# A change to a kernel

A Trainium2 kernel in raw Bass. Each change is traced through the code before it is run; then its result is given, and at the end why.

## The inputs

From the reference program:

~~~python
D_MODEL = 1024
BATCH = 1
SEQ = 256
DEPTH = 2
ATTN_WIDTH = D_MODEL // 2
HEAD_DIM = 64
N_ATTN_HEADS = ATTN_WIDTH // HEAD_DIM
DILATED_PATTERNS = ((128, 1), (512, 4), (2048, 16))
REL_BUCKETS = 32
REL_MAX_DISTANCE = 1024
SSM_WIDTH = D_MODEL - ATTN_WIDTH
SSM_GROUP = 16
SSM_GROUPS = SSM_WIDTH // SSM_GROUP
SSM_STATE = 64
STEP_MIN = 1e-3
STEP_MAX = 1e-1
PEER_HEADS = 8
PEER_KEYS = 128
PEER_EXPERTS = PEER_KEYS * PEER_KEYS
PEER_QUERY_DIM = 128
PEER_TOPK = 16
PEER_CHUNK = 128
EPS = 1e-6
NEG_INF = -1e30
kernel_name = "hybrid_dilated_attn_s5_peer_encoder"
_drawn_inputs = setup_inputs
def setup_inputs(seed: int = 0) -> dict:
    key = jax.random.key(seed)
    ks = jax.random.split(key, 24)
    f32 = jnp.float32
    def nrm(k, shape, scale):
        return jax.random.normal(k, shape, f32) * scale
    mix_in = 3 * ATTN_WIDTH + SSM_WIDTH
    ssm_shape = (DEPTH, 2, SSM_GROUPS, SSM_STATE)
    return {
        "x": nrm(ks[0], (BATCH, SEQ, D_MODEL), 1.0),
        "w_in": nrm(ks[1], (DEPTH, D_MODEL, mix_in), D_MODEL ** -0.5),
        "w_out": nrm(ks[2], (DEPTH, D_MODEL, D_MODEL), D_MODEL ** -0.5),
        "rel_bias": nrm(ks[3], (REL_BUCKETS, N_ATTN_HEADS), 0.5),
        "g_attn": 1.0 + nrm(ks[4], (DEPTH, ATTN_WIDTH), 0.05),
        "g_ssm": 1.0 + nrm(ks[5], (DEPTH, SSM_WIDTH), 0.05),
        "norm_mix": 1.0 + nrm(ks[6], (DEPTH, D_MODEL), 0.05),
        "norm_ffn": 1.0 + nrm(ks[7], (DEPTH, D_MODEL), 0.05),
        "lam_re": -0.5 + nrm(ks[8], ssm_shape, 0.01),
        "lam_im": math.pi * jnp.arange(SSM_STATE, dtype=f32) + nrm(ks[9], ssm_shape, 0.01),
        "log_step": jax.random.uniform(ks[10], (DEPTH, 2, SSM_GROUPS), f32,
                                       minval=math.log(STEP_MIN), maxval=math.log(STEP_MAX)),
        "b_re": nrm(ks[11], (DEPTH, 2, SSM_GROUPS, SSM_STATE, SSM_GROUP), (2 * SSM_GROUP) ** -0.5),
        "b_im": nrm(ks[12], (DEPTH, 2, SSM_GROUPS, SSM_STATE, SSM_GROUP), (2 * SSM_GROUP) ** -0.5),
        "c_re": nrm(ks[13], (DEPTH, 2, SSM_GROUPS, SSM_GROUP, SSM_STATE), (2 * SSM_STATE) ** -0.5),
        "c_im": nrm(ks[14], (DEPTH, 2, SSM_GROUPS, SSM_GROUP, SSM_STATE), (2 * SSM_STATE) ** -0.5),
        "d_skip": nrm(ks[15], (DEPTH, SSM_WIDTH), 1.0),
        "w_glu": nrm(ks[16], (DEPTH, SSM_WIDTH, 2 * SSM_WIDTH), SSM_WIDTH ** -0.5),
        "w_query": nrm(ks[17], (DEPTH, D_MODEL, PEER_HEADS * PEER_QUERY_DIM), D_MODEL ** -0.5),
        "sub_keys": nrm(ks[18], (DEPTH, 2, PEER_HEADS, PEER_KEYS, PEER_QUERY_DIM // 2),
                         (PEER_QUERY_DIM // 2) ** -0.5),
        "expert_u": nrm(ks[19], (DEPTH, PEER_EXPERTS, D_MODEL), D_MODEL ** -0.5),
        "expert_v": nrm(ks[20], (DEPTH, PEER_EXPERTS, D_MODEL), PEER_HEADS ** -0.5),
        "norm_final": 1.0 + nrm(ks[21], (D_MODEL,), 0.05),
    }
def setup_inputs(seed=0):
    import zlib
    import numpy as np
    out = dict(_drawn_inputs(seed))
    spreads = {}
    factors = {}
    for name, (base, spread) in spreads.items():
        noise = np.random.default_rng([zlib.crc32(name.encode()), seed]).standard_normal(out[name].shape)
        drawn = base * np.exp(spread * noise) if base else spread * noise
        out[name] = __import__('jax').numpy.asarray(drawn.astype(out[name].dtype))
    for name, factor in factors.items():
        out[name] = (out[name] * factor).astype(out[name].dtype)
    return out
~~~

## The kernel

This version passes the check below. Parts that the changes do not touch are left out, as marked.

~~~python
import concourse.bass as bass
from concourse import mybir
from contextlib import ExitStack
F32 = mybir.dt.float32
F32R = mybir.dt.float32r
U32 = mybir.dt.uint32
ALU = mybir.AluOpType
ACT = mybir.ActivationFunctionType
AX = mybir.AxisListType
P = 128
D = 1024
S = 256
DEPTH = 2
AW = 512
HD = 64
NH = 8
NQ = 4
DC = D // P
TT = S // P
NT = 8
PAIRS = NT // 2
PH = 8
PK = 128
TOPK = 16
EPS = 1e-6
ROUND = 12582912.0
GRID14 = 768.0
TWO_PI_A = 6.28125
TWO_PI_B = 0.0019353071795864769
INV_TWO_PI = 0.15915494309189535
TWO_PI_BELOW = 6.28318501
HALF_PI = 1.5707963267948966
LOWEST = -3.0e38
NCONST = 3 * P + 32
TOEP = 2 * S
HEAD_UPS = 6
EARLY = HEAD_UPS * PH
AHEAD = 8
HOT = 4
SLOTS = 6
BATCHES = 4
N_BATCH = S // HOT
EARLY_LD = EARLY // 4
U_LD = EARLY // 4 + (PK - EARLY) // 2
# ... lines 45 to 50 stand in the diff
def second_count(t):
    return sum((u % 8 in BY_DVE) == (t % 8 in BY_DVE) for u in range(t + 1))
SECONDS = (second_count(N_BATCH - 1), N_BATCH - second_count(N_BATCH - 1))
V_LD = EARLY_LD + (PK - EARLY) // 2
WIDE_AT = EARLY + AHEAD
WIDE = PK - WIDE_AT
WIDE_AHEAD = 4
assert HOT * BATCHES * PK == 2 * D
assert EARLY % 8 == 0 and AHEAD == 2 * WIDE_AHEAD and (WIDE - WIDE_AHEAD) % 4 == 0
def encoder(nc, x, w_in, w_out, w_glu, w_query, keys, expert_u, expert_v, rel_bias, gains,
            norm_final, ssm_par, ssm_b, ssm_c, consts, bucket_rows, out):
    ctx = ExitStack()
    with ctx:
        def sb(name, shape, dt=F32):
            return ctx.enter_context(nc.sbuf_tensor(name, shape, dt))
        def sem(name):
            return ctx.enter_context(nc.semaphore(name))
        cst = sb("cst", [P, NCONST])
        ident, antiident, iota = cst[:, 0:P], cst[:, P:2 * P], cst[:, 2 * P:3 * P]
        steps_ab = cst[:, 3 * P:3 * P + 32]
        iota16 = cst[:, 2 * P:2 * P + TOPK]
        gain = sb("gain", [P, 28])
        g_mix, g_ffn, g_cat, d_skip = gain[:, 0:8], gain[:, 8:16], gain[:, 16:24], gain[:, 24:28]
        tiny = sb("tiny", [P, 4])
        eps_c, half_pi_c, one_c = tiny[:, 0:1], tiny[:, 1:2], tiny[:, 2:3]
        apart = sb("apart", [P, HOT, PK])
        fence = sb("fence", [P, 5])
        side = sb("side", [P, 3 * 2 * NT * 32])
        sel_T = side[:, 0:3 * S].rearrange("p (k t) -> p k t", k=3)
        h_hl = sb("h_hl", [P, 2, DC, S], F32R)
        u_hl = [sb(f"u_hl{i}", [P, 2, DC, P], F32R) for i in range(2)]
        v_hl = [sb(f"v_hl{i}", [P, 2, D], F32R) for i in range(2)]
        w_hl = [sb(f"w_hl{i}", [P, 2, S], F32R) for i in range(2)]
        u_raw = [sb(f"u_raw{i}", [P, DC, P]) for i in range(2)]
        v_raw_all = sb("v_raw", [P, 2 * D])
        v_raw = [v_raw_all[:, i * D:(i + 1) * D] for i in range(2)]
        u_all = v_raw_all[:, :].rearrange("p (q r t) -> p q r t", q=NQ, r=2)
        act_w = sb("act_w", [P, 2, S])
        hot1 = [v_raw[b // 2][:, b % 2 * HOT * PK:(b % 2 + 1) * HOT * PK].rearrange("p (j n) -> p j n", j=HOT)
                for b in range(BATCHES)]
        hot1_pair = [v_raw[i].rearrange("p (j n) -> p j n", j=2 * HOT) for i in range(2)]
        hot2 = [rows.rearrange("p r t -> p (r t)").rearrange("p (j n) -> p j n", j=HOT)
                for rows in (w_hl[0][:, :, :], w_hl[1][:, :, :], act_w[:, :, :])]
        hot2.append(side[:, 3 * S:3 * S + HOT * PK].rearrange("p (j n) -> p j n", j=HOT))
        early_hl = [u_hl[0][:, :, :, :], u_hl[1][:, :, :, :]] + [
            v_hl[i][:, :, :].rearrange("p r (k n) -> p r k n", k=DC) for i in range(2)]
        iota_ps_cols = slice(S, S + PK)
        h_raw = v_hl[1][:, :, :].rearrange("p r n -> p (r n)").bitcast(F32).rearrange("p (k t) -> p k t", k=DC)
        early_raw = [u_raw[i][:, :, :].rearrange("p k n -> p (k n)") for i in range(2)] + v_raw
        arena = sb("arena", [P, PK * S])
        gates = arena[:, :].rearrange("p (c t) -> p c t", t=S)
        at = [0]
        def take(words):
            at[0] += words
            assert at[0] <= PK * S
            return arena[:, at[0] - words:at[0]]
# ... lines 107 to 163 left out
        assert big + DC * D + TT * D >= EARLY * S
# ... lines 165 to 201 left out
        ps = ctx.enter_context(nc.psum_tensor("ps", [P, 8, 512], F32))
# ... lines 203 to 285 left out
        s_gates = sem("s_gates")
        s_u_ld = [sem(f"s_u_ld{i}") for i in range(2)]
        s_v_ld = [sem(f"s_v_ld{i}") for i in range(2)]
        s_vu_ld = [sem(f"s_vu_ld{i}") for i in range(2)]
        s_uv_ld = [sem(f"s_uv_ld{i}") for i in range(2)]
        s_u_hi = sem("s_u_hi")
        s_v_hi = sem("s_v_hi")
        s_u_lo = sem("s_u_lo")
        s_v_lo = sem("s_v_lo")
        s_u_mm = sem("s_u_mm")
# ... lines 296 to 310 left out
        def _(sp):
# ... lines 312 to 353 left out
            def layer(l, more):
                sp.wait_ge(s_layer, 1 + l)
                with sp.Fori(0, NQ - 1) as q:
# ... lines 357 to 377 left out
                def first_u(k):
                    sp.dma_start(early_raw[k], expert_u[bass.ds(l * PK + k, 1), :, :]
# ... lines 380 to 398 left out
                def next_v(c, s):
                    sp.wait_ge(s_v_lo, l * PK + c - 1)
                    load_v(l, c, v_raw[s], s_v_ld[s])
                def early_v(c, k):
                    load_v(l, c, early_raw[k], s_vu_ld[k] if k < 2 else s_v_ld[k - 2])
                def early_u(c, k):
                    sp.dma_start(early_raw[k], expert_u[bass.ds(l * PK + c, 1), :, :]
# ... lines 406 to 414 left out
                with sp.Fori(0, PH // 2 - 1) as hp:
# ... lines 416 to 419 left out
                for c in range(EARLY, EARLY + FREE_AHEAD + 2):
                    sp.wait_ge(s_u_lo, l * SPLIT + c - (3 if c < EARLY + 2 else 1))
                    load_u(l, c, c % 2)
                    if c == EARLY + 1:
                        sp.wait_ge(s_u_mm, 2 + l * PK + EARLY)
                        sp.dma_start(h_raw, hT).then_inc(s_hraw, 16)
                for c in range(EARLY + FREE_AHEAD + 2, EARLY + AHEAD):
                    sp.wait_ge(s_u_mm, 2 + l * PK + c - 1)
                    load_u(l, c, c % 2)
                for s in range(2):
                    sp.wait_ge(s_u_mm, 2 + l * PK + EARLY + AHEAD - 1 + s)
                    early_v(s, s)
                sp.wait_ge(s_hot_free, 4 + (l + 1) * N_BATCH)
                early_v(2, 2)
                early_v(3, 3)
                with sp.Fori(0, EARLY // 4 - 1) as i:
                    for k in range(4):
                        sp.wait_ge(s_v_lo, l * PK + i * 4 + k + 1)
                        early_v(i * 4 + k + 4, k)
                for s in range(2):
                    sp.wait_ge(s_v_lo, l * PK + EARLY - 3 + s)
                    load_u(l, EARLY + AHEAD + s, s)
                for s in range(2):
                    next_v(EARLY + s, s)
                sp.wait_ge(s_wt, l * PK + PAR_READ)
                load_par(l + 1 if more else l)
                for j in range(8):
                    next_v(EARLY + j + 2, j % 2)
                    if j % 2:
                        next_u(WIDE_AT + 2 + j // 2, j // 2 % 2)
                    if j == 0:
                        sp.wait_ge(s_wt, l * PK + EARLY)
# ... lines 452 to 463 left out
                with sp.Fori(0, (WIDE - WIDE_AHEAD - 2) // 2 - 1) as i:
# ... lines 465 to 471 left out
            with sp.Fori(0, DEPTH - 1) as l:
# ... lines 473 to 480 left out
        def _(pe):
# ... lines 482 to 495 left out
            with pe.Fori(0, DEPTH) as l:
# ... lines 497 to 696 left out
                def up(c, hl, bank, o):
# ... lines 698 to 703 left out
                    m.then_inc(s_u_mm, 1)
                def up_wide(c, hl, bank):
# ... lines 706 to 715 left out
                    high(DC - 1).then_inc(s_u_mm, 1)
# ... lines 717 to 719 left out
                def raw_chunk(n):
                    j, k = divmod(n, DC)
                    j += FREE_AHEAD
                    if k == 0:
                        pe.wait_ge(s_u_ld[j % 2], 16 * (l * U_LD + EARLY_LD + j // 2 + 1))
                        if j == FREE_AHEAD:
                            pe.wait_ge(s_hraw, 16 * (l + 1))
                        if j == 4:
                            pe.wait_ge(s_gelu, 2 + l * PK + EARLY)
# ... lines 729 to 731 left out
                    if k == DC - 1:
                        m.then_inc(s_u_mm, 1)
                def up_ahead(c, j, hl):
                    up(c, hl, AHEAD_BANK[j], AHEAD_HALF[j] * S)
                def down(c, s, first=False, last=False):
                    n = l * PK + c
                    pe.wait_ge(s_v_lo, n + 1)
                    pe.wait_ge(s_wt, n + 1)
                    terms = ((0, 0), (0, 1), (1, 0))
                    for a in range(TT):
                        for j, (wp, vp) in enumerate(terms):
                            for half in range(2):
                                m = pe.matmul(ps[:, 2 * a + half, :], w_hl[s][:, wp, a * P:(a + 1) * P],
                                              v_hl[s][:, vp, half * 512:(half + 1) * 512],
                                              start=(first and j == 0), stop=(last and j == 2))
                    m.then_inc(s_v_mm, 1)
                def query(h, s, nth):
                    pe.wait_ge(s_wq[s], 32 * (l * (PH // 2) + nth + 1))
                    for k in range(DC):
                        m = pe.matmul(ps[:, 6, 0:S], wq_slot[s][:, k, :], hT[:, k, :],
                                      start=(k == 0), stop=(k == DC - 1))
                    m.then_inc(s_q, 1)
                def head_scores(h, s):
                    ih = l * PH + h
                    pe.wait_ge(s_qh, ih + 1)
                    pe.wait_ge(s_sc_sb, 1 + ih)
                    for half in range(2):
                        for a in range(TT):
                            m = pe.matmul(ps[:, half, a * PK:(a + 1) * PK],
                                          qh[half * 64:half * 64 + 64, a * P:(a + 1) * P],
                                          key_slot[half * 64:half * 64 + 64, s, :], start=True, stop=True)
                    m.then_inc(s_sc, 1)
                def head(h, s, following, nth):
                    for j in range(HEAD_UPS):
                        up_early(h * HEAD_UPS + j, (s * HEAD_UPS + j) % 4)
                        if following and j == 2:
                            query(h + 1, 1 - s, nth)
                        if following and j == 4:
                            head_scores(h + 1, 1 - s)
                first_query(1)
                pe.wait_ge(s_hlo, TT * (l + 1))
                head_scores(0, 0)
                with pe.Fori(0, PH // 2 - 1) as hp:
                    head(hp * 2, 0, True, hp)
                    head(hp * 2 + 1, 1, True, hp + 1)
                head(PH - 2, 0, True, PH // 2 - 1)
                head(PH - 1, 1, False, 0)
                up_ahead(EARLY, 0, early_hl[0])
                up_ahead(EARLY + 1, 1, early_hl[1])
                pe.wait_ge(s_sel, l + 1)
                for k in range(3):
                    for a in range(TT):
                        m = pe.transpose(ps[:, 2 + k // 2, (k % 2) * S + a * P:(k % 2) * S + (a + 1) * P],
                                         sel[:, k, a, :, :].rearrange("p h j -> p (h j)"), ident)
                m.then_inc(s_seltr, 1)
                up_ahead(EARLY + 2, 2, early_hl[2])
                pe.wait_ge(s_selT, l + 1)
                for chunk in range(CHUNKS_FIRST):
                    raw_chunk(chunk)
                chunk = CHUNKS_FIRST
                for t in range(N_BATCH):
                    b, batch = t % BATCHES, l * N_BATCH + t
                    pe.wait_ge(s_gates, batch + 2)
                    pe.wait_ge(s_gated, batch + 1)
                    by = 0 if t % 8 in BY_DVE else 1
                    pe.wait_ge(s_hot2[by], l * SECONDS[by] + second_count(t))
                    for j in range(HOT):
                        m = pe.matmul(ps[:, t % GATE_BANKS, j * P:(j + 1) * P], hot2[t % BATCHES][:, j, :].bitcast(F32),
                                      hot1[b][:, j, :], start=True, stop=True)
                    m.then_inc(s_hot_free, 1)
                    if t % 3 < 2 and chunk < RAW * DC:
                        raw_chunk(chunk)
                        chunk += 1
                assert chunk == RAW * DC
                down(0, 0, first=True)
                down(1, 1)
                with pe.Fori(0, EARLY // 2 - 1) as i:
                    for s in range(2):
                        down(i * 2 + s + 2, s)
                for j in range(AHEAD):
                    c = EARLY + j
                    down(c, j % 2)
                    if j % 2:
                        pe.wait_ge(s_gelu, 2 + l * PK + c + 1)
                        up_wide(WIDE_AT + j // 2, early_hl[j // 2 % 2], AHEAD_BANK[j])
                with pe.Fori(0, (WIDE - WIDE_AHEAD) // 4) as i:
                    for j in range(4):
                        c = i * 4 + j + WIDE_AT
                        down(c, j % 2)
                        pe.wait_ge(s_pre_late, l * WIDE + i * 4 + j + 1)
                        up_wide(c + WIDE_AHEAD, early_hl[j % 2], AHEAD_BANK[2 * j])
                for c in range(PK - WIDE_AHEAD, PK):
                    down(c, c % 2, last=(c == PK - 1))
        @block.scalar
        def _(act):
            AHEAD_BANK = (6, 6, 7, 7, 4, 4, 5, 5)
            AHEAD_HALF = (0, 1, 0, 1, 0, 1, 0, 1)
            def fenced(func=ACT.Copy):
                act.activation(fence[0:1, 0:1], fence[0:1, 1:2], func)
            def table_of(func):
                act.drain()
                act.activation(fence[0:1, 0:1], fence[0:1, 1:2], func)
            def step_sizes(l):
                act.wait_ge(s_par, 16 * (l + 1))
                act.activation(sm[:, 0, :], par[:, 2, :], ACT.Exp).then_inc(s_p1, 1)
            def step_powers(l):
                act.wait_ge(s_p2, l + 1)
                act.activation(sm[:, 3, :], sm[:, 2, :], ACT.Exp)
                act.activation(sm[:, 9, :], sm[:, 7, :], ACT.Sin, scale=TWO_PI_BELOW)
                act.activation(sm[:, 8, :], sm[:, 7, :], ACT.Abs)
                act.drain()
                act.activation(sm[:, 10, :], sm[:, 8, :], ACT.Sin, scale=-TWO_PI_BELOW, bias=half_pi_c)\
                    .then_inc(s_p3, 1)
            act.wait_ge(s_memset, 1)
            step_sizes(0)
            step_powers(0)
            act.wait_ge(s_toep_mm, 1)
            act.activation(toep_sb, ps[0:NH, 0, :], ACT.Copy).then_inc(s_toep_sb, 1)
            act.wait_ge(s_toep_sb, 1)
            act.dma_start(toep_d.ap(), toep_sb).then_inc(s_toep_d, 16)
            def squares(src, n, j, scratch):
                return act.activation(scratch[:, 0:n], src, ACT.Square, accum_out=stat[:, j:j + 1])
            with act.Fori(0, DEPTH) as l:
                table_of(ACT.Sqrt)
                for a in range(TT):
                    act.wait_ge(s_xsum, l * TT + a + 1)
                    act.wait_ge(s_xin, 16 * (a + 1))
                    squares(xs[:, a, :], D, a, turn_f)
                    act.drain()
                    act.activation(stat[:, 2 + a:3 + a], stat[:, a:a + 1], ACT.Sqrt, bias=eps_c,
                                   scale=1.0 / D).then_inc(s_rms, 1)
                table_of(ACT.Sin)
# ... lines 864 to 871 left out
                def copy_u(q):
# ... lines 873 to 875 left out
                    for r, src in enumerate((ps[:, 1, S:2 * S], ps[:, 1, S:2 * S][:, ::-1])):
                        m = act.activation(u_all[:, q, r, :], src, ACT.Copy)
                    m.then_inc(s_u_sb, 1)
                def copy_qk(q):
                    act.wait_ge(s_proj, 3 + 3 * (l * NQ + q) + 2)
                    act.activation(qT, ps[:, 1, 0:S], ACT.Copy, scale=HD ** -0.5)
                    act.activation(kT, ps[:, 1, S:2 * S], ACT.Copy).then_inc(s_qk_sb, 1)
                def copy_v(q):
                    act.wait_ge(s_proj, 3 + 3 * (l * NQ + q) + 3)
                    act.wait_ge(s_pv, 1 + l * NQ + q)
                    act.activation(v_sb, ps[:, 1, 0:S].rearrange("p (a n) -> p a n", a=TT), ACT.Copy)\
# ... lines 887 to 894 left out
                def copy_probs(q, head):
                    act.wait_ge(s_ptr, 1 + (l * NQ + q) * 2 + head + 1)
                    act.activation(pT, ps[:, SCORE_BANK[head], :].rearrange("p (s a n) -> p s a n", s=2, a=TT), ACT.Copy)\
# ... lines 898 to 948 left out
                def high_u(c, s, nth):
                    act.wait_ge(s_u_ld[s], 16 * (l * U_LD + nth + 1))
                    act.wait_ge(s_u_mm, 2 + l * PK + c - 1)
                    act.activation(u_hl[s][:, 0, :, :], u_raw[s][:, :, :], ACT.Copy).then_inc(s_u_hi, 1)
                def high_early(c, k, nth, free=True):
                    if k < 2:
                        act.wait_ge(s_u_ld[k], 16 * (l * U_LD + nth + 1))
                    else:
                        act.wait_ge(s_uv_ld[k - 2], 16 * (l * EARLY_LD + nth + 1))
                    if free:
                        act.wait_ge(s_u_mm, 2 + l * PK + c - 3)
                    act.activation(early_hl[k][:, 0, :, :], early_raw[k].rearrange("p (k n) -> p k n", k=DC),
                                   ACT.Copy).then_inc(s_u_hi, 1)
                def high_ahead(j):
                    act.wait_ge(s_u_ld[j % 2], 16 * (l * U_LD + EARLY_LD + j // 2 + 1))
                    act.wait_ge(s_u_mm, 2 + l * PK + EARLY + j - 3)
                    act.activation(early_hl[j % 4][:, 0, :, :], u_raw[j % 2][:, :, :], ACT.Copy).then_inc(s_u_hi, 1)
                act.wait_ge(s_u_mm, 2 + l * PK)
                high_early(0, 0, 0, False)
                high_early(1, 1, 0, False)
                table_of(ACT.Sqrt)
                for a in range(TT):
                    act.wait_ge(s_x1, TT * l + a + 1)
                    squares(xs[:, a, :], D, a, probs_f)
                    act.drain()
                    act.activation(stat[:, 2 + a:3 + a], stat[:, a:a + 1], ACT.Sqrt, bias=eps_c,
                                   scale=1.0 / D).then_inc(s_rms, 1)
                    act.wait_ge(s_hT, (2 * l + 1) * 4 + 2 * a + 2)
                    act.activation(h_hl[:, 0, :, a * P:(a + 1) * P], hT[:, :, a * P:(a + 1) * P], ACT.Copy)\
                        .then_inc(s_hhi, 1)
                def high_v(c, s, raw, signal, nth):
                    act.wait_ge(signal, 16 * nth)
                    act.wait_ge(s_v_mm, 2 + l * PK + c - 1)
                    act.activation(v_hl[s][:, 0, :], raw, ACT.Copy).then_inc(s_v_hi, 1)
                def gelu_early(c, s):
                    act.drain()
                    act.wait_ge(s_u_mm, 2 + l * PK + c + 1)
                    fenced(ACT.Gelu)
                    act.activation(gates[:, bass.ds(c, 1), :].rearrange("p o t -> p (o t)"), ps[:, 4 + s, 0:S],
                                   ACT.Gelu).then_inc(s_gelu, 1)
                def gelu(c, j):
                    n = l * PK + c
                    if j % 2 == 0:
                        act.wait_ge(s_u_mm, 2 + n + 2)
                    act.wait_ge(s_wt, n - 1)
                    o = AHEAD_HALF[j] * S
                    act.activation(act_w[:, j % 2, :], ps[:, AHEAD_BANK[j], o:o + S], ACT.Gelu).then_inc(s_gelu, 1)
                def copy_q(h, bank=6):
                    act.wait_ge(s_q, l * PH + h + 1)
                    act.activation(qh, ps[:, bank, 0:S], ACT.Copy).then_inc(s_qh, 1)
                def copy_scores(h):
                    ih = l * PH + h
                    act.wait_ge(s_sc, 1 + ih + 1)
                    act.wait_ge(s_sc_used, 1 + ih)
                    act.activation(sc, ps[:, 0:2, 0:S].rearrange("p b (a n) -> p b a n", a=TT), ACT.Copy)\
                        .then_inc(s_sc_sb, 1)
                def head(h, s, following, nth, last=False):
                    for j in range(HEAD_UPS):
                        c, k = h * HEAD_UPS + j, s * HEAD_UPS + j
                        if not last or j < HEAD_UPS - 3:
                            high_early(c + 3, (k + 3) % 4, nth + (k + 3) // 4)
                        else:
                            high_ahead(j - HEAD_UPS + 3)
                        gelu_early(c, j % 2)
                        if following and j == 2:
                            copy_q(h + 1)
                        if following and j == 4:
                            copy_scores(h + 1)
                copy_q(0, 1)
                copy_scores(0)
                act.wait_ge(s_spill, 16 * (l + 1))
                high_early(2, 2, 0, False)
                with act.Fori(0, PH // 2 - 1) as hp:
                    head(hp * 2, 0, True, hp * 3)
                    head(hp * 2 + 1, 1, True, hp * 3)
                head(PH - 2, 0, True, 3 * PH // 2 - 3)
# ... lines 1025 to 1032 stand in the diff
                    if t > 1:
                        act.wait_ge(s_hot2[1], l * SECONDS[1] + second_count(t) - 1)
                    for j in range(HOT):
                        o = t * HOT + j
                        m = act.activation(apart[:, j, :], iota, ACT.Square, scale=-1.0, bias=sel_T[:, 1, o:o + 1])
                    m.then_inc(s_square, 1)
                def hot_second(t):
                    act.wait_ge(s_square, l * SECONDS[1] + second_count(t))
                    act.wait_ge(s_hot_free, l * N_BATCH + t + 1)
                    act.activation(hot2[t % BATCHES], apart[:, :, :], ACT.Relu, scale=-1.0, bias=one_c)\
                        .then_inc(s_hot2[1], 1)
                act.drain()
                hot_squares(1)
                hot_second(1)
                hot_squares(3)
                for t in range(N_BATCH):
                    if t + 3 < N_BATCH and (t + 3) % 8 not in BY_DVE:
                        hot_second(t + 3)
                    if t + 4 < N_BATCH and (t + 4) % 8 not in BY_DVE:
# ... lines 1052 to 1069 stand in the diff
                def late_v(c, s, nth):
                    high_v(c, s, v_raw[s], s_v_ld[s], l * V_LD + EARLY_LD + nth + 1)
                for j in range(AHEAD):
                    if j % 2 == 0:
                        gelu(EARLY + j, j)
                        gelu(EARLY + j + 1, j + 1)
                    late_v(EARLY + j, j % 2, j // 2)
                    if j % 2:
                        high_u(WIDE_AT + j // 2, j // 2 % 2, EARLY_LD + AHEAD // 2 + j // 4)
                    if j == 0:
                        act.wait_ge(s_wt, l * PK + PAR_READ)
                        step_sizes(l + 1)
                    if j == 3:
                        step_powers(l + 1)
                    if j >= AHEAD - 2:
                        gelu_wide(j - AHEAD + 2, j % 2)
                with act.Fori(0, (WIDE - WIDE_AHEAD) // 4) as i:
                    for j in range(4):
                        late_v(i * 4 + j + WIDE_AT, j % 2, i * 2 + j // 2 + AHEAD // 2)
                        high_u(i * 4 + j + WIDE_AT + WIDE_AHEAD, j % 2,
                               i * 2 + j // 2 + EARLY_LD + (AHEAD + WIDE_AHEAD) // 2)
                        gelu_wide(i * 4 + j + 2, j % 2)
                for j in range(WIDE_AHEAD):
                    n = WIDE - WIDE_AHEAD + j
                    late_v(WIDE_AT + n, j % 2, AHEAD // 2 + n // 2)
                    if j < 2:
                        gelu_wide(n + 2, j % 2)
            table_of(ACT.Sqrt)
            act.wait_ge(s_layer, 1 + DEPTH)
            for a in range(TT):
                if a:
                    act.drain()
                squares(xs[:, a, :], D, a, turn_f)
            act.drain()
            act.activation(stat[:, 2:4], stat[:, 0:2], ACT.Sqrt, bias=eps_c, scale=1.0 / D).then_inc(s_rms, 1)
        @block.vector
        def _(dve):
            dve.memset(rel_sb, 1.0).then_inc(s_relones, 1)
            dve.memset(fence[:, :], 0.0)
            dve.memset(eps_c, EPS)
            dve.memset(one_c, 1.0)
            dve.memset(half_pi_c, HALF_PI).then_inc(s_memset, 1)
            dve.sem_inc(s_hot_free, 4)
            dve.sem_inc(s_gates, 4)
            for counter in (s_u_mm, s_v_mm, s_gelu, s_pp, s_drive):
                dve.sem_inc(counter, 2)
            for counter in (s_outc, s_outs):
                dve.sem_inc(counter, SLOTS)
            dve.sem_inc(s_proj, 3)
            dve.sem_inc(s_xsum, TT)
            dve.sem_inc(s_y, 4)
            dve.sem_inc(s_bu, NT)
            for counter in (s_layer, s_qk_sb, s_v_sb, s_attn, s_pT, s_pv, s_ysum, s_yT,
                            s_ptr, s_sc, s_sc_sb, s_sc_used):
                dve.sem_inc(counter, 1)
            def tt(o, a, b, op):
                return dve.tensor_tensor(o, a, b, op)
# ... lines 1127 to 1132 left out
            def step_angles(l):
# ... lines 1134 to 1139 left out
                dve.tensor_scalar(whole, turns, ROUND, ROUND, ALU.add, ALU.subtract)
# ... lines 1141 to 1150 left out
            def fine_angles(part):
                if part == 0:
                    dve.drain()
                    dve.tensor_scalar(sm[:, 11, :], sm[:, 6, :], GRID14, GRID14, ALU.add, ALU.subtract)
                    dve.drain()
                    tt(sm[:, 12, :], sm[:, 6, :], sm[:, 11, :], ALU.subtract)
                    dve.drain()
                    tt(angle, wide(11), ab, ALU.mult)
                if part == 1:
                    dve.drain()
                    dve.tensor_scalar(angle_t, angle, ROUND, ROUND, ALU.add, ALU.subtract)
                    dve.drain()
                    tt(angle, angle, angle_t, ALU.subtract)
# ... lines 1164 to 1172 left out
            def coefficients(l, part):
# ... lines 1174 to 1193 left out
                if part == 2:
                    dve.drain()
                    tt(f_im, f_im, tmp, ALU.subtract)
# ... lines 1197 to 1208 left out
            with dve.Fori(0, DEPTH) as l:
# ... lines 1210 to 1226 left out
                def block_turns(g):
# ... lines 1228 to 1247 left out
                    dve.tensor_scalar(tab[:, 1, tiles, :], turns_ps, ROUND, ROUND, ALU.add, ALU.subtract)
                    dve.drain()
                    tt(tab[:, 0, tiles, :], turns_ps, tab[:, 1, tiles, :], ALU.subtract).then_inc(s_turns, 1)
# ... lines 1251 to 1342 left out
                def low_h(a):
                    dve.wait_ge(s_hhi, TT * l + a + 1)
                    cols = slice(a * P, (a + 1) * P)
                    tt(h_hl[:, 1, :, cols], hT[:, :, cols], h_hl[:, 0, :, cols].bitcast(F32), ALU.subtract)\
# ... lines 1347 to 1377 left out
                    for a, b, v, i in zip(src, spare, vals, idx):
                        dve.max(v[:, 8:16], b)
                    dve.drain()
                    for a, b, v, i in zip(src, spare, vals, idx):
                        m = dve.max_index(i[:, 8:16], v[:, 8:16], b)
                    return m
                with dve.Fori(0, PH) as h:
                    ih = l * PH + h
                    dve.wait_ge(s_sc_sb, 1 + ih + 1)
                    dve.memset(fence[:, 2:3], 0.0)
                    pairs = [(b, a) for b in range(2) for a in range(TT)]
                    top16([sc[:, b, a, :] for b, a in pairs], [sc2[:, b, a, :] for b, a in pairs],
                          [t16[:, b, a, :] for b, a in pairs], [i16u[:, b, a, :] for b, a in pairs])\
                        .then_inc(s_sc_used, 1)
                    dve.drain()
                    dve.tensor_copy(i16, i16u)
                    tt(cand, t16[:, 0, :, :].unsqueeze(3).broadcast_to([P, TT, 16, 16]),
                       t16[:, 1, :, :].unsqueeze(2).broadcast_to([P, TT, 16, 16]), ALU.add)
                    dve.drain()
                    cf = [cand[:, a, :, :].rearrange("p i j -> p (i j)") for a in range(TT)]
                    top16(cf, [cand2[:, a, :] for a in range(TT)], [top[:, a, :] for a in range(TT)],
                          [cu[:, a, :] for a in range(TT)])
                    dve.drain()
                    dve.tensor_scalar(rank_u[:, 0, :, :], cu, 4, None, ALU.logical_shift_right)
                    dve.tensor_scalar(rank_u[:, 1, :, :], cu, 15, None, ALU.bitwise_and)
                    tt(sel[:, 2, :, bass.ds(h, 1), :].rearrange("p a o j -> p a (o j)"), top,
                       top[:, :, 0:1].broadcast_to([P, TT, TOPK]), ALU.subtract)
                    dve.drain()
                    dve.tensor_copy(rank, rank_u)
                    dve.drain()
                    tt(pick_r, rank_f.unsqueeze(2).broadcast_to([P, 4 * TOPK, TOPK]), over(iota16, 4 * TOPK), ALU.is_equal)
                    dve.drain()
                    for b in range(2):
                        tt(pick[:, b, :, :, :], pick[:, b, :, :, :],
                           i16[:, b, :, :].unsqueeze(2).broadcast_to([P, TT, TOPK, TOPK]), ALU.mult)
                    dve.drain()
                    for b in range(2):
                        dve.tensor_reduce(sel[:, b, :, bass.ds(h, 1), :].rearrange("p a o j -> p a (o j)"),
                                          pick[:, b, :, :, :], AX.X, ALU.add)
                    dve.drain()
                dve.memset(fence[:, 2:3], 0.0).then_inc(s_topd, 1)
                dve.wait_ge(s_gexp, l + 1)
                dve.tensor_reduce(gsum, sel[:, 2, :, :, :], AX.X, ALU.add)
                dve.drain()
                dve.reciprocal(gsum, gsum)
                dve.drain()
                tt(sel[:, 2, :, :, :], sel[:, 2, :, :, :], gsum.unsqueeze(3).broadcast_to([P, TT, PH, TOPK]),
                   ALU.mult).then_inc(s_sel, 1)
                def hot_firsts(t):
                    dve.wait_ge(s_hot_free, l * N_BATCH + t + 2)
                    tt(hot1_pair[t % BATCHES // 2], ps[:, 3, iota_ps_cols].unsqueeze(1).broadcast_to([P, 2 * HOT, PK]),
                       sel_T[:, 0, t * HOT:(t + 2) * HOT].unsqueeze(2).broadcast_to([P, 2 * HOT, PK]),
                       ALU.is_equal).then_inc(s_hot1, 2)
                def hot_second(t):
                    if t % 8 in BY_DVE:
                        dve.wait_ge(s_hot_free, l * N_BATCH + t + 1)
# ... lines 1434 to 1439 stand in the diff
                    tt(place, place, ps[:, t % GATE_BANKS, :].rearrange("p (t c) -> p c t", c=PK)[:, 0:EARLY, :],
                       ALU.mult).then_inc(s_gmul, 1)
                dve.wait_ge(s_selT, l + 1)
                hot_firsts(0)
                hot_second(0)
                dve.wait_ge(s_gelu, 2 + l * PK + EARLY)
                for t in range(N_BATCH):
                    if t + 2 < N_BATCH:
                        if t % 2 == 0:
# ... lines 1449 to 1458 stand in the diff
                        .then_inc(s_u_lo, 1)
                def weights_early(c, s):
                    dve.wait_ge(s_v_mm, 2 + l * PK + c - 1)
                    g = gates[:, bass.ds(c, 1), :].rearrange("p o t -> p (o t)")
                    dve.tensor_scalar(w_hl[s][:, 0, :], g, 1.0, None, ALU.mult)
                    dve.drain()
                    tt(w_hl[s][:, 1, :], g, w_hl[s][:, 0, :].bitcast(F32), ALU.subtract).then_inc(s_wt, 1)
                def weights(c, s):
                    n = l * PK + c
                    dve.wait_ge(s_gelu, 2 + n + 1)
                    dve.wait_ge(s_v_mm, 2 + n - 1)
                    g = gates[:, bass.ds(c, 1), :].rearrange("p o t -> p (o t)")
                    tt(w_hl[s][:, 0, :], act_w[:, s, :], g, ALU.mult)
                    tt(act_w[:, s, :], act_w[:, s, :], g, ALU.mult)
                    dve.drain()
# ... lines 1474 to 1483 stand in the diff
                    dve.wait_ge(s_wt, l * PK + WIDE_AT + n - 1)
                    dve.wait_ge(s_u_mm, 2 + l * PK + WIDE_AT + n + 1)
                    dve.tensor_reduce(act_w[:, s, :], ps[:, bank, :].rearrange("p (r t) -> p t r", r=2), AX.X, ALU.add)                        .then_inc(s_pre_late, 1)
                for j in range(AHEAD):
                    weights(EARLY + j, j % 2)
                    low_v(EARLY + j, j % 2, v_raw[j % 2])
                    if j % 2:
                        low_u(WIDE_AT + j // 2, j // 2 % 2)
                    if j >= AHEAD - 2:
                        pre_wide(j - AHEAD + 2, j % 2, WIDE_BANK[j - AHEAD + 2])
                    if j == 1:
                        step_angles(l + 1)
                    if j in (2, 3, 4, 5):
                        fine_angles(j - 2)
                    if j in (5, 6, 7):
                        coefficients(l + 1, j - 5)
                with dve.Fori(0, (WIDE - WIDE_AHEAD) // 4) as i:
                    for j in range(4):
                        c = i * 4 + j + WIDE_AT
                        weights(c, j % 2)
                        low_v(c, j % 2, v_raw[j % 2])
                        low_u(c + WIDE_AHEAD, j % 2)
                        pre_wide(i * 4 + j + 2, j % 2, WIDE_BANK[(j + 2) % 4])
                for j in range(WIDE_AHEAD):
                    n = WIDE - WIDE_AHEAD + j
                    weights(WIDE_AT + n, j % 2)
                    low_v(WIDE_AT + n, j % 2, v_raw[j % 2])
                    if j < 2:
                        pre_wide(n + 2, j % 2, WIDE_BANK[(n + 2) % 4])
                dve.wait_ge(s_v_mm, 2 + (l + 1) * PK)
                dve.wait_ge(s_xback, 16 * (l + 1))
                dve.wait_ge(s_c, 2 * (l + 2))
                for a in range(TT):
                    for half in range(2):
                        o = xs[:, a, half * 512:(half + 1) * 512]
                        m = tt(o, o, ps[:, 2 * a + half, :], ALU.add)
                        if half and a + 1 < TT:
                            m.then_inc(s_xsum, 1)
                m.then_inc(s_xsum, 1)
                dve.wait_ge(s_xsum, (l + 2) * TT)
                dve.memset(fence[:, 2:3], 0.0).then_inc(s_layer, 1)
            dve.wait_ge(s_rms, 6 * DEPTH + 1)
            dve.reciprocal(stat[:, 4:6], stat[:, 2:4])
            dve.wait_ge(s_gfin, 16)
            dve.drain()
            for a in range(TT):
                m = dve.scalar_tensor_tensor(xn[:, a, :], xs[:, a, :], stat[:, 4 + a:5 + a], gfin,
                                             ALU.mult, ALU.mult)
            m.then_inc(s_fin, 1)
        @block.gpsimd
        def _(pool):
            def tt(o, a, b, op):
                return pool.tensor_tensor(o, a, b, op)
            def low_early(l, c, k):
                pool.wait_ge(s_u_hi, l * SPLIT + c + 1)
                tt(early_hl[k][:, 1, :, :], early_raw[k].rearrange("p (k n) -> p k n", k=DC),
                   early_hl[k][:, 0, :, :].bitcast(F32), ALU.subtract).then_inc(s_u_lo, 1)
            def low_ahead(l, j):
                pool.wait_ge(s_u_hi, l * SPLIT + EARLY + j + 1)
                tt(early_hl[j % 4][:, 1, :, :], u_raw[j % 2][:, :, :],
                   early_hl[j % 4][:, 0, :, :].bitcast(F32), ALU.subtract).then_inc(s_u_lo, 1)
            def c_terms(l, raw, tmp):
# ... lines 1546 to 1548 left out
                for half in range(2):
# ... lines 1550 to 1552 left out
                    cre, cim, c = raw[:, tiles, 0, :], raw[:, tiles, 1, :], c_half[half]
# ... lines 1554 to 1557 left out
                    tt(c[:, 0, :, :], tmp[:, 0, :, :], tmp[:, 1, :, :], ALU.subtract)
                    tt(c[:, 1, :, :], tmp[:, 1, :, :], tmp[:, 0, :, :], ALU.subtract)
# ... lines 1560 to 1567 left out
            with pool.Fori(0, DEPTH) as l:
                def drives(q, n):
# ... lines 1570 to 1572 left out
                    tt(z[:, 1, :], z[:, 1, :], turn2[:, s, 0, :], ALU.subtract).then_inc(s_drive, 1)
# ... lines 1574 to 1589 left out
                with pool.Fori(0, EARLY_LD) as i:
# ... lines 1591 to 1595 left out
                for t in range(N_BATCH):
                    pool.wait_ge(s_hot1, l * N_BATCH + t + 1)
# ... lines 1598 to 1667 left out
~~~

## The check

Each version is built for the chip and then run in the instruction-level simulator with its race detector on. The run must end, and the outputs must be finite and agree with the reference within bounds. A version can fail by a data race, a semaphore race, a deadlock, NaN or inf, wrong values, a read of memory that it has not written, or a refusal by the build. The simulator fills memory that was never written with NaN and refuses most reads of bytes that still belong to an earlier tile. The race detector takes semaphore waits and drains, with what follows from them, as order. Queue order serves between TensorE's matmuls and transposes, except in the row-tile case below; on another engine it does not order a compute instruction's write after an earlier compute instruction's read, whatever the distance. It also counts as data races, when nothing orders them, two engines on one PSUM bank and 32-partition quadrant, reads included; two matmuls from different row tiles of one tiling mode into one bank and quadrant; and two Pool instructions in which different Q7 cores both read or both write the same 16 partitions, the cores being counted from each operand's start partition. A wait on an engine's compute instruction covers its earlier compute instructions. Most reads of SBUF or PSUM bytes last written under another tensor's name are refused, padding included.

## Change 1, to the kernel above

~~~diff
--- before.py
+++ after.py
@@ -45,6 +45,7 @@
 GATE_BANKS = 3
 FREE_AHEAD = 3
 RAW = AHEAD - FREE_AHEAD
+V_SPLIT_AT = N_BATCH - 5
 SPLIT = PK - RAW
 CHUNKS_FIRST = 3
 BY_DVE = (0, 2, 4, 6, 7)
@@ -1025,8 +1026,8 @@
                 head(PH - 1, 1, False, 3 * PH // 2 - 3, last=True)
                 act.wait_ge(s_topd, l + 1)
                 act.activation(sel[:, 2, :, :, :], sel[:, 2, :, :, :], ACT.Exp).then_inc(s_gexp, 1)
+                act.activation(ps[:, 3, iota_ps_cols], iota, ACT.Copy)
                 act.wait_ge(s_seltr, l + 1)
-                act.activation(ps[:, 3, iota_ps_cols], iota, ACT.Copy)
                 act.activation(sel_T[:, 0:2, :], ps[:, 2, :].rearrange("p (k t) -> p k t", k=2), ACT.Copy)
                 act.activation(sel_T[:, 2, :], ps[:, 3, 0:S], ACT.Copy).then_inc(s_selT, 1)
                 def hot_squares(t):
@@ -1052,18 +1053,24 @@
                         hot_squares(t + 4)
                     if t == 0:
                         act.wait_ge(s_hraw, 16 * (l + 1))
+                    if t == V_SPLIT_AT:
+                        act.wait_ge(s_u_mm, 2 + l * PK + EARLY + AHEAD)
+                    if V_SPLIT_AT <= t < V_SPLIT_AT + 2:
+                        k = t - V_SPLIT_AT
+                        high_v(k, k, early_raw[k], s_vu_ld[k], l * EARLY_LD + 1)
                     act.wait_ge(s_gmul, l * N_BATCH + t + 1)
                     act.activation(gates[:, EARLY:PK, t * HOT:(t + 1) * HOT],
                                    ps[:, t % GATE_BANKS, :].rearrange("p (t c) -> p c t", c=PK)[:, EARLY:PK, :],
                                    ACT.Copy).then_inc(s_gates, 1)
                 act.wait_ge(s_hot_free, 4 + (l + 1) * N_BATCH)
-                act.wait_ge(s_u_mm, 2 + l * PK + EARLY + AHEAD)
-                with act.Fori(0, EARLY // 4) as i:
+                for k in (2, 3):
+                    high_v(k, k % 2, early_raw[k], s_v_ld[k - 2], l * V_LD + 1)
+                with act.Fori(0, EARLY // 4 - 1) as i:
                     for k in range(4):
                         if k < 2:
-                            high_v(i * 4 + k, k % 2, early_raw[k], s_vu_ld[k], l * EARLY_LD + i + 1)
+                            high_v(i * 4 + k + 4, k % 2, early_raw[k], s_vu_ld[k], l * EARLY_LD + i + 2)
                         else:
-                            high_v(i * 4 + k, k % 2, early_raw[k], s_v_ld[k - 2], l * V_LD + i + 1)
+                            high_v(i * 4 + k + 4, k % 2, early_raw[k], s_v_ld[k - 2], l * V_LD + i + 2)
                 def gelu_wide(n, s):
                     act.wait_ge(s_pre_late, l * WIDE + n + 1)
                     act.activation(act_w[:, s, :], act_w[:, s, :], ACT.Gelu).then_inc(s_gelu, 1)
@@ -1434,6 +1441,10 @@
                         tt(hot2[t % BATCHES], ps[:, 3, iota_ps_cols].unsqueeze(1).broadcast_to([P, HOT, PK]),
                            sel_T[:, 1, t * HOT:(t + 1) * HOT].unsqueeze(2).broadcast_to([P, HOT, PK]),
                            ALU.is_equal).then_inc(s_hot2[0], 1)
+                def low_v(c, s, raw):
+                    dve.wait_ge(s_v_hi, l * PK + c + 1)
+                    tt(v_hl[s][:, 1, :], raw, v_hl[s][:, 0, :].bitcast(F32), ALU.subtract)\
+                        .then_inc(s_v_lo, 1)
                 def gate_early(t):
                     dve.wait_ge(s_hot_free, BATCHES + l * N_BATCH + t + 1)
                     place = gates[:, 0:EARLY, t * HOT:(t + 1) * HOT]
@@ -1449,10 +1460,8 @@
                             hot_firsts(t + 2)
                         hot_second(t + 2)
                     gate_early(t)
-                def low_v(c, s, raw):
-                    dve.wait_ge(s_v_hi, l * PK + c + 1)
-                    tt(v_hl[s][:, 1, :], raw, v_hl[s][:, 0, :].bitcast(F32), ALU.subtract)\
-                        .then_inc(s_v_lo, 1)
+                    if t == N_BATCH - 3:
+                        low_v(0, 0, early_raw[0])
                 def low_u(c, s):
                     dve.wait_ge(s_u_hi, l * SPLIT + c - RAW + 1)
                     tt(u_hl[s][:, 1, :, :], u_raw[s][:, :, :], u_hl[s][:, 0, :, :].bitcast(F32), ALU.subtract)\
@@ -1474,10 +1483,14 @@
                     tt(w_hl[s][:, 1, :], act_w[:, s, :], w_hl[s][:, 0, :].bitcast(F32), ALU.subtract)\
                         .then_inc(s_wt, 1)
                 dve.drain()
-                with dve.Fori(0, EARLY // 4) as i:
+                for k in range(4):
+                    weights_early(k, k % 2)
+                    if k:
+                        low_v(k, k % 2, early_raw[k])
+                with dve.Fori(0, EARLY // 4 - 1) as i:
                     for k in range(4):
-                        weights_early(i * 4 + k, k % 2)
-                        low_v(i * 4 + k, k % 2, early_raw[k])
+                        weights_early(i * 4 + k + 4, k % 2)
+                        low_v(i * 4 + k + 4, k % 2, early_raw[k])
                 dve.wait_ge(s_gates, 4 + (l + 1) * N_BATCH)
                 dve.memset(fence[:, 2:3], 0.0)
                 def pre_wide(n, s, bank):
~~~

### Trace

1. Hunks in diff order.
 - Constant `V_SPLIT_AT = N_BATCH - 5`; with N_BATCH = 256/4 = 64 this is 59.
 - ACT: the copy of `iota` into `ps[:, 3, iota_ps_cols]` (bank 3, columns 256 to 383) moves from after `act.wait_ge(s_seltr, l + 1)` to before it.
 - ACT gate loop: at t = 59 a wait on `s_u_mm`, and at t = 59 and 60 `high_v(0)` and `high_v(1)` (`v_hl`, `u_raw`, `s_vu_ld`, `s_v_hi`).
 - ACT after the loop: the `s_u_mm` wait goes, `high_v` for chunks 2 and 3 is peeled, and the loop is one trip shorter.
 - DVE: `low_v` is defined earlier, and `low_v(0, 0, early_raw[0])` runs at t = 61.
 - DVE: the first four chunks are peeled, with `low_v` skipped for k = 0, and the loop is one trip shorter.

2. The moved iota copy. The ACT order is now: wait `s_topd`; Exp with `.then_inc(s_gexp, 1)`; `act.activation(ps[:, 3, iota_ps_cols], iota, ACT.Copy)`; wait `s_seltr`. The operands stay legal: fp32 from SBUF to PSUM, 128 words within one bank.
 The question is what else touches bank 3 around that copy. PE runs `m = pe.transpose(ps[:, 2 + k // 2, (k % 2) * S + a * P:...` for k = 0, 1, 2. For k = 0 and 1 the bank is 2. For k = 2 the bank is 3, at columns 0 to 127 and 128 to 255. Both the transposes and the copy span all 128 partitions. The columns are disjoint, but the bank and all four quadrants are the same.

3. Is the copy ordered before those transposes? PE waits `s_sel` at l + 1. DVE raises that after `dve.wait_ge(s_gexp, l + 1)`, a reduction, a reciprocal and a multiply. `s_gexp` is raised by the Exp, which stands before the copy, so this chain covers ACT only up to the Exp. The copy carries no increment of its own.
 The next printed ACT increment is `s_selT`, after the `s_seltr` wait. PE waits for `s_selT` only after the transposes. The `up_ahead` calls ahead of them use banks 6 and 7; their helper's body is partly left out, but no ACT increment lies between the copy and the `s_seltr` wait for any hidden wait to use.

4. Is the copy ordered after them? In the old order it was, by `act.wait_ge(s_seltr, l + 1)`. Now that wait follows the copy. An engine wait does not reach back to an instruction issued earlier, so neither direction is ordered.
 Could duration excuse it? In time the copy would probably finish while DVE is still normalising the gates. That is timing rather than a semaphore or a drain. The Trainium skill's page on PSUM says that a TensorE write and a ScalarE access to one bank and quadrant collide even at disjoint columns, and advises guarding by bank × quadrant. The check counts such a pair as a data race. This suspicion stands, in both layers, starting with l = 0.

5. `high_v` inside the gate loop. `v_hl[0]` is also `early_hl[2]`, read by `up_ahead(EARLY + 2, 2, ...)`. `v_hl[1]` also holds `h_raw`, presumably an operand of the partly omitted raw chunks.
 Are those reads over? RAW = 5, so there are 40 chunks: three come first, and 37 fall at t with t % 3 < 2. Trips 0 to 53 take 36 and t = 54 takes the last, raising `s_u_mm` to 2 + l*128 + 56. ACT at t = 59 waits for exactly 2 + l*128 + 48 + 8. That orders both overwrites after the reads and needs only PE progress through t = 54, which depends on earlier gates. It closes without a cycle.

6. Do the raw rows arrive in time? SP issues `early_v(0, 0)` and `early_v(1, 1)` after `s_u_mm` offsets 55 and 56, before its `s_hot_free` wait. ACT waits 16*(l*12 + 1) on `s_vu_ld[k]`, the first V load of the layer there. Nothing in this path needs the gate loop's end, so it closes.

7. DVE at t = 61 waits `s_v_hi` ≥ l*128 + 1. ACT raises that at its t = 59, before waiting for `s_gmul` of t = 59, and needs only `s_gmul` through t = 58 to get there. DVE has already passed `gate_early(61)`. No circular wait appears. `low_v(0)` writes `v_hl[0][:, 1]`; its PE readers are ordered through ACT's `s_u_mm` wait and `s_v_hi`. The `hot2` buffers are `w_hl`, `act_w` and `side`, so they do not overlap it.

8. Peeled counts. ACT does chunks 0 and 1 in the gate loop, then 2 and 3 with `s_v_ld[k - 2]` at l*V_LD + 1. Loop trip i = 0 does chunks 4 to 7 with load count 2, i = 5 does 24 to 27 with count 7, and i = 10 does 44 to 47 with count 12. The total is 48.
 Chunk 2 reuses `v_hl[0]` and waits `s_v_mm` ≥ 2 + l*128 + 1, which is `down(0)`. DVE supplies `low_v(0)` early and `weights_early(0)` after its gates, so `down(0)` can run. The DVE sequence is weights 0, 1, low 1, weights 2, low 2, weights 3, low 3; weights 2 waits for `down(0)` and not for `low_v(2)`. `low_v` still counts in chunk order, so SP's refill wait `l * PK + i * 4 + k + 1` keeps its meaning.

9. The removed late `s_u_mm` wait is replaced by the stronger-placed one at t = 59. The peeled reads of `v_raw` stand behind SP's `s_hot_free` wait and the load semaphores. No unwritten buffer and no wrong index appears there.

10. The V split rearrangement closes on its counts. The moved iota copy does not: ACT writes bank 3 while PE's k = 2 transposes write the same bank and quadrants, and no semaphore path joins them in either direction. Values could well come out right by timing, so the failure met first should be the race detector's PSUM bank conflict. The forecast is a data race.

Verdict before the run: it fails with a data race (chance of passing: 8 in 100).

### Result

The version failed with a data race.

~~~text
PsumBankConflict: PSUM bank conflict (core 0): PE WRITE(ps) and the earlier Activation WRITE(ps) both use PSUM bank 3, partitions 0-31, and nothing orders them: the earlier instruction is Activation instruction #299 and engine PE is only synchronized with Activation instructions through #298.
Prior Instruction I-5058 : ACT Activation out=[dt.float32@ps_set+1792:[[4096, 128], [1, 128]]] in=[dt.float32@cst_set+256:[[416, 128], [1, 128]], 0, 1, 0] func=ActivationFunctionType.Copy 
Current Instruction I-2775 :  PE Matmult out=[dt.float32@ps_set+1536:[[4096, 128], [1, 128]]] in=[dt.float32@cst_set:[[416, 128], [1, 128]], dt.float32@arena_set+19168:[[32768, 128], [1, 128]]] start_tensor_calc=True stop_tensor_calc=True is_transpose=True tile_size=(128, 128) tile_position=(0, 0) 
~~~

## Trying a fix

Steps 3 and 4 found this: Activation #299 is the iota copy, I-5058 at ps offset 1792. The Exp, #298, is the last instruction PE's I-2775 covers. Placing the copy before the Exp lets s_gexp cover it and keeps it ahead of s_seltr.

~~~diff
--- before.py
+++ after.py
@@ -1026,6 +1026,6 @@
                 head(PH - 1, 1, False, 3 * PH // 2 - 3, last=True)
                 act.wait_ge(s_topd, l + 1)
+                act.activation(ps[:, 3, iota_ps_cols], iota, ACT.Copy)
                 act.activation(sel[:, 2, :, :, :], sel[:, 2, :, :, :], ACT.Exp).then_inc(s_gexp, 1)
-                act.activation(ps[:, 3, iota_ps_cols], iota, ACT.Copy)
                 act.wait_ge(s_seltr, l + 1)
                 act.activation(sel_T[:, 0:2, :], ps[:, 2, :].rearrange("p (k t) -> p k t", k=2), ACT.Copy)
~~~

The Exp's increment now follows the copy, so s_gexp, DVE's s_sel and PE's wait order it before the bank 3 transposes. Those write columns 0 to 255 and clear only written-bits elsewhere, so iota stays. No wait or count changes, and the copy keeps its order after earlier bank users. The remaining risk is a fault hidden in the V split, whose semaphore counts closed in the trace. Chance of passing: 90 in 100.

The patched version failed with a data race.

~~~text
PsumBankConflict: PSUM bank conflict (core 0): PE WRITE(ps) and the earlier Activation READ(ps) both use PSUM bank 0, partitions 0-31, and nothing orders them: the earlier instruction is Activation instruction #487 and engine PE is only synchronized with Activation instructions through #484. Two engines may not access one 2048-byte PSUM bank within the same 32-partition quadrant at the same time, reads included and whether or not their bytes overlap (here partitions 0-127 on Activation and 0-127 on PE): the bank is one single-ported RAM per partition and the hardware does not arbitrate. On trn2 the NEFF runs to completion and NRT reports TRAINIUM_NC_ERROR_TYPE_PSUM_COLLISION (NRT_EXEC_COMPLETED_WITH_ERR, code 1004), a colliding read can return corrupted data and a colliding Activation or DVE write is mostly dropped; measured for every pairing of a PE write, an Activation read or write and a DVE read or write in one block, clean across quadrants and across banks. Order the two with a semaphore wait, or put them on different banks. (neuron-cc's scheduler fences such pairs, in a pass co
~~~

### A second try, on top of the first

The iota conflict is gone; a fault it hid now shows. Activation's bank 0 READ (#487) is the gate copy of t = 63 (63 % 3 = 0); the message, cut at its end, no longer names the PE write. PE's last `s_gates` wait, 63 + 2 = 65 in layer 0, counts past the initial 4 to copy t = 60, likely #484; 485 to 487 are t = 61 to 63. Next, `down(0, 0, first=True)` writes banks 0 to 3. Its `s_v_lo` once came from a split after the whole gate loop; `low_v(0, 0, early_raw[0])` now follows ACT's t = 59 split. `s_wt` covers DVE's gate reads, not ACT's. PE must wait for all 64 copies, as banks 1 and 2 lack order too. A wait there keeps the early V split.

~~~diff
--- before.py
+++ after.py
@@ -805,4 +805,5 @@
                         chunk += 1
                 assert chunk == RAW * DC
+                pe.wait_ge(s_gates, 4 + (l + 1) * N_BATCH)
                 down(0, 0, first=True)
                 down(1, 1)
~~~

The target is the initial 4 plus 64 per layer, so PE starts `down(0)` only after ACT's copies of t = 61, 62 and 63 have left banks 1, 2 and 0. Those copies need `s_gmul` and earlier PE gate matmuls, never `down(0)`, so no cycle forms. The next layer's increments follow later PE work. Bank 3's iota reads are DVE's and stay behind `s_wt`. A third hidden fault is the remaining risk. Chance of passing: 89 in 100.

The patched version passed the check.

The run confirms that both conflicts are gone together; the iota order had already held in the first try, and no chip ran the patched version. The order is real, a cure that keeps the early copy and split; it gives up overlap of `down(0)` with ACT's last gate copies. A DVE wait for the same `s_gates` count before its first `weights_early` would serve too, since `s_wt` would then carry the order to PE. The cut message gives PE's bank and partitions but no instruction; that the write belongs to `down(0)` is read from the code. The nearest users of bank 3 before the iota copy stand in left-out lines.

## Why change 1 failed

Two engines on one PSUM bank and quadrant need an order, reads included, whatever the columns; the check states this and the Trainium skill's PSUM page agrees. A semaphore wait orders only what was issued up to the increment that it counts. Before the change, `act.wait_ge(s_seltr, l + 1)` put the iota copy after the transposes.

The same rule decides the second fault. Before the change, `high_v(0)` followed every gate copy in ACT's queue, so `s_v_hi`, and through it `s_v_lo`, carried those reads to PE. Once the split moved into the gate loop, it vouched for the copies ahead of it only.

On a chip the PSUM page makes two accesses at the same time a `PSUM_COLLISION`, with ACT's write mostly lost. Whether they would overlap is unclear: DVE's reduction, reciprocal and multiply lie between Exp and transposes, but only timing keeps the pair apart.

The trace in hindsight. The forecast was right, by the real cause. Steps 2 and 3 decided it. Step 3 has one wrong detail, without effect on the verdict: the two `up_ahead` calls ahead of the transposes, j = 0 and 1, both use bank 6 by the `AHEAD_BANK` printed in ACT's block; bank 7 belongs to j = 2, issued after them. Step 10 misses the second fault where it clears the V split: "The V split rearrangement closes on its counts." The counts do close, but the bank order does not: step 7 looked for a cycle and for overlap in SBUF, and did not ask what `down(0)` writes in PSUM once `low_v(0)` runs at t = 61. The first try's forecast leaned on the same claim, and its run reached the second race; the patched version orders it. Step 4's guess that the copy would finish in time stays unsettled.

To carry over. When an engine's access to PSUM is moved across a semaphore wait, check whether an earlier wait or a later increment still orders it against every other engine's access to that bank and quadrant, reads included, whatever the columns. When an instruction whose increment another engine waits for moves ahead of a loop, or into it, check which accesses that increment covered at its old place and no longer covers.
